# Rescheduled prompt attention units, late mix loads, weight splits and top-k steps across the output-projection and first-expert phase

A Trainium2 kernel in Tile, reviewed for correctness before it was run.

## The reference

~~~python
import math
import jax, jax.numpy as jnp
from jax import lax
import numpy as np
D_MODEL = 1024
BATCH = 1
SEQ = 512
DEPTH = 1
DEC_BATCH = 1
DEC_SEQ = 2048
PAST_LEN = 128
HEAD_DIM = 64
DIFF_HEADS = D_MODEL // (4 * HEAD_DIM)
DIFF_VDIM = 2 * HEAD_DIM
DIFF_WIDTH = DIFF_HEADS * DIFF_VDIM
SWA_HEADS = D_MODEL // (2 * HEAD_DIM)
SWA_KV_HEADS = SWA_HEADS // 4
SWA_GROUP = SWA_HEADS // SWA_KV_HEADS
SWA_WIDTH = SWA_HEADS * HEAD_DIM
MIX_WIDTH = DIFF_WIDTH + SWA_WIDTH
WINDOW = 128
BLOCK = 128
QBLOCK = 128
N_EXPERTS = 16
EXPERT_FF = 1024
CAPACITY_FACTOR = 2
ROPE_THETA = 10000.0
EPS = 1e-6
W_DQ = DIFF_HEADS * 2 * HEAD_DIM
W_DK = DIFF_HEADS * 2 * HEAD_DIM
W_DV = DIFF_WIDTH
W_SQ = SWA_HEADS * HEAD_DIM
W_SK = SWA_KV_HEADS * HEAD_DIM
W_SV = SWA_KV_HEADS * HEAD_DIM
IN_WIDTH = W_DQ + W_DK + W_DV + W_SQ + W_SK + W_SV
kernel_name = "hymba_diff_band_gqa_expert_choice_encoder"
def rmsnorm(x, g):
    xf = x.astype(jnp.float32)
    y = xf * lax.rsqrt(jnp.mean(xf * xf, axis=-1, keepdims=True) + EPS) * g.astype(jnp.float32)
    return y.astype(x.dtype)
def rope(x):
    S, d = x.shape[1], x.shape[-1]
    inv = 1.0 / (ROPE_THETA ** (jnp.arange(0, d, 2, dtype=jnp.float32) / d))
    ang = jnp.arange(S, dtype=jnp.float32)[:, None] * inv[None, :]
    ang = jnp.concatenate([ang, ang], axis=-1)
    shape = (1, S) + (1,) * (x.ndim - 3) + (d,)
    cos = jnp.cos(ang).reshape(shape)
    sin = jnp.sin(ang).reshape(shape)
    xf = x.astype(jnp.float32)
    x1, x2 = xf[..., : d // 2], xf[..., d // 2:]
    rot = jnp.concatenate([-x2, x1], axis=-1)
    return (xf * cos + rot * sin).astype(x.dtype)
def diff_attention(q, k, v, lam):
    B, S, H, _, d = q.shape
    nb = S // QBLOCK
    scale = 1.0 / math.sqrt(d)
    qb = q.reshape(B, nb, QBLOCK, H, 2, d).transpose(1, 0, 2, 3, 4, 5)
    def one_block(qblk):
        s = jnp.einsum('bqhcd,bkhcd->bhcqk', qblk, k).astype(jnp.float32) * scale
        p = jax.nn.softmax(s, axis=-1)
        a = p[:, :, 0] - lam * p[:, :, 1]
        return jnp.einsum('bhqk,bkhe->bqhe', a.astype(v.dtype), v)
    o = lax.map(one_block, qb)
    return o.transpose(1, 0, 2, 3, 4).reshape(B, S, H, v.shape[-1])
def band_gqa_attention(q, k, v, sink):
    B, S, Hkv, G, d = q.shape
    nb = S // BLOCK
    scale = 1.0 / math.sqrt(d)
    pad = ((0, 0), (BLOCK, BLOCK), (0, 0), (0, 0))
    kp = jnp.pad(k, pad)
    vp = jnp.pad(v, pad)
    def bands(t):
        return jnp.concatenate(
            [t[:, i * BLOCK: i * BLOCK + S].reshape(B, nb, BLOCK, Hkv, d) for i in range(3)], axis=2)
    kb, vb = bands(kp), bands(vp)
    qb = q.reshape(B, nb, BLOCK, Hkv, G, d)
    s = jnp.einsum('bnqhgd,bnkhd->bnhgqk', qb, kb).astype(jnp.float32) * scale
    blk = jnp.arange(nb)[:, None, None] * BLOCK
    qpos = blk + jnp.arange(BLOCK)[None, :, None]
    kpos = blk - BLOCK + jnp.arange(3 * BLOCK)[None, None, :]
    valid = (jnp.abs(qpos - kpos) <= WINDOW) & (kpos >= 0) & (kpos < S)
    s = jnp.where(valid[None, :, None, None], s, -1e30)
    sink_col = jnp.broadcast_to(sink.astype(jnp.float32)[None, None, :, :, None, None],
                                s.shape[:-1] + (1,))
    p = jax.nn.softmax(jnp.concatenate([s, sink_col], axis=-1), axis=-1)[..., :-1]
    o = jnp.einsum('bnhgqk,bnkhd->bnqhgd', p.astype(v.dtype), vb)
    return o.reshape(B, S, Hkv * G * d)
def expert_choice_ffn(x, w_router, w_gate, w_up, w_down):
    B, S, D = x.shape
    T = B * S
    C = CAPACITY_FACTOR * T // N_EXPERTS
    xt = x.reshape(T, D)
    aff = jax.nn.softmax(jnp.dot(xt, w_router).astype(jnp.float32), axis=-1)
    gates, idx = lax.top_k(aff.T, C)
    xe = xt[idx]
    h = jax.nn.silu(jnp.einsum('ecd,edf->ecf', xe, w_gate)) * jnp.einsum('ecd,edf->ecf', xe, w_up)
    ye = jnp.einsum('ecf,efd->ecd', h, w_down) * gates[..., None].astype(x.dtype)
    y = jnp.zeros((T, D), x.dtype).at[idx.reshape(-1)].add(ye.reshape(-1, D))
    return y.reshape(B, S, D)
def trunk(x, attn_norm, w_in, diff_q_norm, diff_k_norm, lambda_q1, lambda_k1, lambda_q2, lambda_k2,
          diff_subln, swa_q_norm, swa_k_norm, swa_sink, w_out, ffn_norm, w_router, w_gate, w_up, w_down):
    B, S, _ = x.shape
    offs = np.cumsum([W_DQ, W_DK, W_DV, W_SQ, W_SK]).tolist()
    for l in range(DEPTH):
        lam_init = 0.8 - 0.6 * math.exp(-0.3 * l)
        z = jnp.dot(rmsnorm(x, attn_norm[l]), w_in[l])
        dq, dk, dv, sq, sk, sv = jnp.split(z, offs, axis=-1)
        dq = rope(rmsnorm(dq.reshape(B, S, DIFF_HEADS, 2, HEAD_DIM), diff_q_norm[l]))
        dk = rope(rmsnorm(dk.reshape(B, S, DIFF_HEADS, 2, HEAD_DIM), diff_k_norm[l]))
        dv = dv.reshape(B, S, DIFF_HEADS, DIFF_VDIM)
        lam = (jnp.exp(jnp.sum(lambda_q1[l].astype(jnp.float32) * lambda_k1[l].astype(jnp.float32)))
               - jnp.exp(jnp.sum(lambda_q2[l].astype(jnp.float32) * lambda_k2[l].astype(jnp.float32)))
               + lam_init)
        do = diff_attention(dq, dk, dv, lam)
        do = (rmsnorm(do, diff_subln[l]) * (1.0 - lam_init)).reshape(B, S, DIFF_WIDTH)
        sq = rope(rmsnorm(sq.reshape(B, S, SWA_KV_HEADS, SWA_GROUP, HEAD_DIM), swa_q_norm[l]))
        sk = rope(rmsnorm(sk.reshape(B, S, SWA_KV_HEADS, HEAD_DIM), swa_k_norm[l]))
        sv = sv.reshape(B, S, SWA_KV_HEADS, HEAD_DIM)
        so = band_gqa_attention(sq, sk, sv, swa_sink[l].reshape(SWA_KV_HEADS, SWA_GROUP))
        x = x + jnp.dot(jnp.concatenate([do, so], axis=-1), w_out[l])
        x = x + expert_choice_ffn(rmsnorm(x, ffn_norm[l]), w_router[l], w_gate[l], w_up[l], w_down[l])
    return x
def setup_inputs(seed: int = 0) -> dict:
    key = jax.random.key(seed)
    ks = jax.random.split(key, 24)
    f32 = jnp.float32
    nrm = lambda k, shape, s: jax.random.normal(k, shape, f32) * s
    gain = lambda k, shape: 1.0 + 0.05 * jax.random.normal(k, shape, f32)
    return {
        "x_prompt": nrm(ks[0], (BATCH, SEQ, D_MODEL), 1.0),
        "x_sample": nrm(ks[1], (DEC_BATCH, DEC_SEQ, D_MODEL), 1.0),
        "attn_norm": gain(ks[2], (DEPTH, D_MODEL)),
        "w_in": nrm(ks[3], (DEPTH, D_MODEL, IN_WIDTH), D_MODEL ** -0.5),
        "diff_q_norm": gain(ks[4], (DEPTH, HEAD_DIM)),
        "diff_k_norm": gain(ks[5], (DEPTH, HEAD_DIM)),
        "lambda_q1": nrm(ks[6], (DEPTH, HEAD_DIM), 0.1),
        "lambda_k1": nrm(ks[7], (DEPTH, HEAD_DIM), 0.1),
        "lambda_q2": nrm(ks[8], (DEPTH, HEAD_DIM), 0.1),
        "lambda_k2": nrm(ks[9], (DEPTH, HEAD_DIM), 0.1),
        "diff_subln": gain(ks[10], (DEPTH, DIFF_VDIM)),
        "swa_q_norm": gain(ks[11], (DEPTH, HEAD_DIM)),
        "swa_k_norm": gain(ks[12], (DEPTH, HEAD_DIM)),
        "swa_sink": nrm(ks[13], (DEPTH, SWA_HEADS), 0.5),
        "w_out": nrm(ks[14], (DEPTH, MIX_WIDTH, D_MODEL), MIX_WIDTH ** -0.5),
        "ffn_norm": gain(ks[15], (DEPTH, D_MODEL)),
        "w_router": nrm(ks[16], (DEPTH, D_MODEL, N_EXPERTS), D_MODEL ** -0.5),
        "w_gate": nrm(ks[17], (DEPTH, N_EXPERTS, D_MODEL, EXPERT_FF), D_MODEL ** -0.5),
        "w_up": nrm(ks[18], (DEPTH, N_EXPERTS, D_MODEL, EXPERT_FF), D_MODEL ** -0.5),
        "w_down": nrm(ks[19], (DEPTH, N_EXPERTS, EXPERT_FF, D_MODEL), EXPERT_FF ** -0.5),
    }
def reference(x_prompt, x_sample, attn_norm, w_in, diff_q_norm, diff_k_norm, lambda_q1, lambda_k1,
              lambda_q2, lambda_k2, diff_subln, swa_q_norm, swa_k_norm, swa_sink, w_out, ffn_norm,
              w_router, w_gate, w_up, w_down):
    y_prompt = trunk(x_prompt, attn_norm, w_in, diff_q_norm, diff_k_norm, lambda_q1, lambda_k1,
                     lambda_q2, lambda_k2, diff_subln, swa_q_norm, swa_k_norm, swa_sink, w_out,
                     ffn_norm, w_router, w_gate, w_up, w_down)
    y_sample = trunk(x_sample, attn_norm, w_in, diff_q_norm, diff_k_norm, lambda_q1, lambda_k1,
                     lambda_q2, lambda_k2, diff_subln, swa_q_norm, swa_k_norm, swa_sink, w_out,
                     ffn_norm, w_router, w_gate, w_up, w_down)
    return (y_prompt, y_sample)
_drawn_inputs = setup_inputs
def setup_inputs(seed=0):
    import zlib
    import numpy as np
    out = dict(_drawn_inputs(seed))
    spreads = {}
    factors = {'lambda_q1': 87.24,
     'lambda_k2': 100.924,
     'swa_q_norm': 6.672,
     'swa_k_norm': 8.0,
     'swa_sink': 8.0,
     'lambda_k1': 3.313}
    for name, (base, spread) in spreads.items():
        noise = np.random.default_rng([zlib.crc32(name.encode()), seed]).standard_normal(out[name].shape)
        drawn = base * np.exp(spread * noise) if base else spread * noise
        out[name] = __import__('jax').numpy.asarray(drawn.astype(out[name].dtype))
    for name, factor in factors.items():
        out[name] = (out[name] * factor).astype(out[name].dtype)
    return out
~~~

## The kernel before

This version passed the check below.

Parts that the change does not touch are left out, as marked.

~~~python
import math
from contextlib import ExitStack
import concourse.bass as bass
import concourse.tile as tile
from concourse import mybir
from concourse.masks import make_identity
F32 = mybir.dt.float32
F32R = mybir.dt.float32r
BF = mybir.dt.bfloat16
I32 = mybir.dt.int32
AF = mybir.ActivationFunctionType
OP = mybir.AluOpType
AX = mybir.AxisListType.X
PSUM = bass.MemoryType.PSUM
DRAM = bass.MemoryType.DRAM
P = 128
D = 1024
KD = D // P
HD = 64
NS, NP = 16, 4
NB = NS + NP
T = NB * P
HEADS = 4
E = 16
CS, CP = 256, 64
NTOK = CS + CP
FF = 1024
SCALE = 1.0 / math.sqrt(HD)
EPS = 1e-6
LAM_INIT = 0.8 - 0.6 * math.exp(-0.3 * 0)
NEG = -1e30
class Plan:
# ... lines 33 to 60 left out
    def run(s):
        n = len(s.ops)
        after = [[] for _ in range(n)]
        left = [len(o[4]) for o in s.ops]
        for i, o in enumerate(s.ops):
            for d in o[4]:
                after[d].append(i)
# ... lines 68 to 92 left out
def hybrid_encoder_kernel(tc, a, out_s, out_p):
    nc = tc.nc
    ctx = ExitStack()
    def pool(stack, name, bufs=1, space=None, side=None):
        if space is DRAM:
            return stack.enter_context(tc.tile_pool(name=name, bufs=bufs, space=space))
# ... lines 99 to 101 left out
        return stack.enter_context(tc.tile_pool(name=name, bufs=bufs, reuse_waits="tile", **kw))
    with ctx:
# ... lines 104 to 107 left out
        q_d = dram.tile([HEADS, 2, P, T], F32, name="q_d")
        k_d = dram.tile([HEADS, 2, P, T], F32, name="k_d")
        v_d = dram.tile([T, 512], F32, name="v_d")
        do_d = dram.tile([T, 512], F32, name="do_d")
        so_d = dram.tile([512, T], F32, name="so_d")
        n2s_d = dram.tile([NS * P, D], F32, name="n2s_d")
        n2p_d = dram.tile([NP * P, D], F32, name="n2p_d")
        rstd_all = keep.tile([P, NB], F32, name="rstd_all")
        epsx_all = keep.tile([P, NB], F32, name="epsx_all")
        attn_g = cst.tile([P, KD], F32, name="attn_g")
        ident = cst.tile([P, P], F32, name="ident")
        ones = cst.tile([P, P], BF, name="ones")
        tri = cst.tile([P, P], BF, name="tri")
        nhalf = cst.tile([P, 8], F32, name="nhalf")
        subln8 = cst.tile([P, 2 * HD], F32, name="subln8")
        nsink = cst.tile([P, 8], F32, name="nsink")
        neglam = cst.tile([P, 1], F32, name="neglam")
        iota_s = cst.tile([P, CS], BF, name="iota_s")
        iota_p = cst.tile([P, 2 * CP], BF, name="iota_p")
        pid_i = cst.tile([P, NS], I32, name="pid_i")
        bid_i = cst.tile([P, NS], I32, name="bid_i")
# ... lines 129 to 146 left out
        with ExitStack() as st:
# ... lines 148 to 159 left out
            def load_xr(b):
                xr = xrp.tile([P, KD, P], F32, name="xr")
                nc.sync.dma_start(xr, a["xT"][b])
                return xr
            def x_tiles(p=None):
                return [(p or xsp).tile([P, KD, P], F32R, name=f"x{c}", bufs=1 if p else 2) for c in "hl"]
# ... lines 166 to 170 left out
            def load_xtok(b):
                xt = xtp.tile([P, D], F32, name="xtok", tag="xtok")
                nc.sync.dma_start(xt, a["x"][b * P:(b + 1) * P, :])
                return xt
            def stats(b, xt):
                s = wk.tile([P, 2], F32, name="xstat")
# ... lines 177 to 180 left out
            def load_w(src, h, fine=False):
                raw = wr.tile([P, 4, 512], F32, name="wraw")
# ... lines 183 to 187 left out
            def load_cs():
                cs = []
                for i in range(2):
                    t = xtp.tile([P, NS, HD], F32, name="cs", tag="xtok")
# ... lines 192 to 194 left out
            def load_g(name):
                return bcast_row(wk.tile([P, HD], F32, name="grow"), a[name], HD)
            def rope_table(cs, g, i, eng=nc.vector):
                gc = one.tile([P, NS, HD], F32, name=f"gc{i}")
                gs = one.tile([P, NS, HD], F32, name=f"gs{i}")
# ... lines 200 to 203 left out
            def squares(z, n):
                sq = wk.tile([P, 512], F32, name="sq")
                nc.scalar.activation(sq[:, :n], z, AF.Square)
                return sq
            def rope_1(z, G, tab, b, sq_first=True, eng=nc.gpsimd):
# ... lines 209 to 213 left out
                t1 = (wk.tile([P, 512], F32, name="t1") if G == 8 else smp.tile([P, P], F32, name="t1k", bufs=2))
                t2 = wk.tile([P, 512], F32, name="t2")
# ... lines 216 to 226 left out
            def rope_2(r):
                t1, sq, G, b = r
                n = G * HD
                ss = wk.tile([P, 8], F32, name="ss")
                nc.vector.tensor_reduce(ss[:, :G], sq[:, :n].rearrange("p (g d) -> p g d", d=HD), axis=AX, op=OP.add)
                nc.vector.tensor_scalar(ss[:, :G], ss[:, :G], 1.0 / HD, epsx_all[:, b:b + 1], op0=OP.mult, op1=OP.add)
                f = wk.tile([P, 8], F32, name="f")
# ... lines 234 to 241 left out
            def split_pairs(pk, q, n):
                for h in range(n):
                    nc.tensor.transpose(pk[:, h, :], q[:, h * P:(h + 1) * P], ident)
                hl = wk.tile([P, HEADS, 2, P], F32R, name="hl")
# ... lines 246 to 248 left out
            def store_pairs(dst, q, b):
                pk = ps1.tile([P, HEADS, P], F32, name="pk", tag="pk")
                hl = split_pairs(pk, q, HEADS)
                nc.sync.dma_start(dst[:, :, :, b * P:(b + 1) * P].rearrange("h s p t -> p (h s) t"),
                                  hl.rearrange("p h s t -> p (h s) t").bitcast(F32))
            def zt(tag="z"):
                return ps.tile([P, 512], F32, name=tag, tag=tag)
# ... lines 256 to 262 left out
            def new_w(p, name):
                t = p.tile([P, KD, 2, 512], F32R, name=name)
# ... lines 265 to 273 left out
            jp_i = one.tile([P, P], I32, name="jp_i")
            nc.gpsimd.iota(jp_i, pattern=[[1, P]], base=0, channel_multiplier=-1)
            io_i = one.tile([P, CS], I32, name="io_i", tag="misc")
# ... lines 277 to 279 left out
            Z, R, X = {}, {}, {}
            W = [new_w(wp0, "w0")]
# ... lines 282 to 353 left out
            def consts_1():
# ... lines 355 to 361 left out
                lam = one.tile([P, 4, HD], F32, name="lam", tag="misc")
                for i, n in enumerate(("q1", "k1", "q2", "k2")):
                    bcast_row(lam[:, i], a["lambda_" + n], HD)
                return lam
            def consts_2(lam):
                nc.vector.tensor_scalar(nsink, nsink, -1.0, None, op0=OP.mult)
                nc.vector.tensor_scalar(subln8, subln8, 1.0 - LAM_INIT, None, op0=OP.mult)
                lam_e = one.tile([P, 2], F32, name="lam_e")
# ... lines 370 to 375 left out
            RING = 4
            SQ, SV, SM, RK, RQ, M8, PS, PT, PO, BO = ({} for _ in range(10))
            for b in range(3, NB):
# ... lines 379 to 401 left out
                if end:
# ... lines 403 to 405 left out
                    kv_raw = wr.tile([P, 8, 256], F32, name="kv_raw", tag="wraw")
# ... lines 407 to 425 left out
            w1 = wp1.tile([P, 2 * KD * 512], F32R, name="w1")
# ... lines 427 to 429 left out
            skT = w1[:, 2 * KD * 256:2 * KD * 256 + n].rearrange("p (g s t) -> p g s t", g=2, s=2)
            sq2 = w1[:, 2 * KD * 256 + n:].rearrange("p (h r t) -> p h r t", h=HEADS, r=2)
            def values(b, z):
                v = wk.tile([P, 512], F32, name="vv", tag="vv")
                nc.scalar.activation(v, z, AF.Copy, scale=rstd_all[:, b:b + 1])
                nc.sync.dma_start(v_d[b * P:(b + 1) * P, :], v)
            z0 = zt("bt")
            proj(z0, X[0], wv, 512, lambda k: store_pairs(q_d, R[NB - 1, 0][0], NB - 1) if k == 7 else None)
            for k in range(KD):
                split_k(wkv, kv_raw[:, k, :], k)
# ... lines 440 to 445 left out
            mask3 = smp.tile([P, 3 * P], F32, name="mask3")
# ... lines 447 to 449 left out
            def store_k(b):
                t1, f, G = RK[b]
                kd = smp.tile([P, 2, 2, HD], F32, name="kd", bufs=2)
# ... lines 453 to 455 left out
            def store_k2(b):
                pk = ps1.tile([P, HEADS, P], F32, name="pk", tag="pk")
# ... lines 458 to 469 left out
            def store_qi(b, i):
                half = [slice(r * HD, (r + 1) * HD) for r in range(2)]
                if i == 0:
                    pk = PS[b] = ps1.tile([P, HEADS, P], F32, name="pk", tag="pk")
                    for p in range(HEADS):
                        nc.tensor.transpose(pk[:, p, :], RQ[b][0][:, p * P:(p + 1) * P], ident)
                elif i == 1:
                    SQ[b] = sq2 if b % 2 else smp.tile([P, HEADS, 2, P], F32R, name="sqs", bufs=1)
# ... lines 478 to 488 left out
            def band_s(b, h):
# ... lines 490 to 493 left out
                s = PS[b, h] = ps.tile([P, 3 * P], F32, name="bs")
                nc.tensor.matmul(s[:, :w], SQ[b][:, h, :], skT[:, g, 0, keys], start=True, stop=False)
                nc.tensor.matmul(s[:, :w], SQ[b][:, h, :], skT[:, g, 1, keys], start=False, stop=True)
            def band_m(b, h):
# ... lines 498 to 500 left out
                if h == 0:
                    M8[b] = wk.tile([P, 5, 8], F32, name="m8")
                s = PS.pop((b, h))
                sm = SM[b, h] = smp.tile([P, 3 * P], F32, name="sm", bufs=7)
# ... lines 505 to 528 left out
            def band_t(b, h):
                nk = window(b)[1]
                p = PS[b, h] = ps.tile([P, 3, P], F32, name="bt")
# ... lines 532 to 534 left out
            def band_h(b, h):
                nk = window(b)[1]
                c, i = divmod(h, 2)
                if i == 0:
                    PT[b, c] = ptp.tile([P, 2, 3, 2, P], F32R, name="pt")
# ... lines 540 to 545 left out
            def band_v(b, c):
# ... lines 547 to 549 left out
                if c % 2 == 0:
                    PO[b, g] = ps1.tile([P, 2, 2, P], F32, name="po", tag="po")
# ... lines 552 to 557 left out
            def band_o(b, g, i):
                po = PO[b, g].rearrange("p c i t -> p (c i) t")
                if i == 0:
                    o = BO[b, g] = wk.tile([P, 4, P], F32, name="bo", tag="vv" if b < NB - 1 else "t2")
# ... lines 562 to 568 left out
            def kv_post(b, z):
                r1 = rope_1(z[:, :128], 2, tab_k, b, False)
                v = smp.tile([P, 2, 2, HD], F32R, name="sv", bufs=5)
# ... lines 572 to 592 left out
            def tick(dt):
                clock[0] += dt
                while True:
                    due = [e for e in events if e[2] is not None and e[0] <= clock[0]]
                    if not due:
                        return
                    e = min(due, key=lambda e: e[:2])
                    events[e[1]] = (e[0], e[1], None, None)
                    e[2](*e[3])
            def part_k(b):
                zk = zt()
                proj(zk[:, :256], X[b], wkv, 256, lambda k: tick(1))
                kv = kv_post(b, zk)
                at(3, kv_post2, b, *kv)
                at(14, store_k, b)
                at(22, store_k2, b)
            def part_q(b):
                z = zt()
                proj(z, X[b], wq, 512, lambda k: tick(2))
                r1 = rope_1(z, 8, tab_q, b, False)
                at(10, rope_q, b, r1)
                at(14, lambda: rope_b(RQ[b], nc.gpsimd))
                at(34, store_q, b)
            def part_v(b):
                z = zt()
                proj(z, X[b], wv, 512, lambda k: tick(2))
                values(b, z)
            def band_ops(b, h):
# ... lines 621 to 638 left out
                if h % 4 == 3:
                    ops += [(40, e, d, [po], [o], r, band_o, g, i) for i, (e, d, r) in enumerate(
                        (("act", 0.55, ("vv" if b < NB - 1 else "t2", 2, o)), ("dve", 0.6, None), ("pool", 1.1, None)))]
                return ops
# ... lines 643 to 646 left out
            def drain():
                left = {(f, args) for _, _, f, args in events if f is not None}
                ops = [(40 * b + 5 * h + op[0], b, h, op) for b in range(NB - 3, NB) for h in range(8) for op in band_ops(b, h)]
                pl = Plan()
                for i, (e, d) in enumerate((("pe", 0.45), ("act", 1.0), ("dve", 1.1))):
                    pl.op(0, e, d, store_qi, NB - 1, i, w=[("q", NB - 1)])
                for _, b, h, (_, e, d, r, w, ring, f, *args) in sorted(ops, key=lambda op: op[0]):
                    if b > NB - 3 or (f, (b, *args)) in left:
                        pl.op(8 * b + h, e, d, f, b, *args, r=[*r, (b, "m8")], w=w, ring=ring)
# ... lines 656 to 682 left out
        with ExitStack() as st:
# ... lines 684 to 694 left out
            def load_keys(h):
                k = (kp1 if h % 2 else kp0).tile([P, 2, 2, NS * P], F32R, name="kd")
                load_k(k, k_d[h, :, :, :NS * P].rearrange("s (c d) t -> d c s t", d=HD))
                keys[h] = k
            def load_values(h):
                v = vp.tile([P, NS, P], F32, name="vd")
                nc.sync.dma_start(v, v_d[:NS * P, h * P:(h + 1) * P].rearrange("(b p) d -> p b d", p=P))
                values[h] = v
            def load_queries(h, i):
                q = queries[h, i] = qp.tile([P, 2, 4 * P], F32R, name="qd")
# ... lines 705 to 707 left out
            def load_prompt(h):
                t = pp.tile([P, 6, NP * P], F32R, name="ph")
# ... lines 710 to 714 left out
                v = pp.tile([P, NP, P], F32, name="pv")
                nc.sync.dma_start(v, v_d[NS * P:, h * P:(h + 1) * P].rearrange("(b p) d -> p b d", p=P))
                prompts[h] = k, t[:, 4:], v
            VW = 768
            class Unit:
                small = False
                def __init__(u, n, h, i):
                    u.n, u.h, u.i, u.nb = n, h, i, NP if u.small else NS
                    u.S = {}
                def keys(u, c, hl, k0):
# ... lines 725 to 732 left out
                def q(u, j):
                    c, half = divmod(j, 2)
                    s = u.S[j] = pss.tile([P, 1024], F32, name="s")
                    for jj in range(2):
                        u.qk(s[:, jj * 512:(jj + 1) * 512], c, half * 1024 + jj * 512)
                def m(u, j):
                    if j == 0:
                        u.mx = wk.tile([P, 2, 3], F32, name="cmx")
# ... lines 741 to 744 left out
                def exp(u, j):
                    c, half = divmod(j, 2)
                    if j == 0:
                        u.pr = {}
                        u.sm = wk.tile([P, 2, 2], F32, name="csum")
                    if half == 0:
                        u.pr[c] = pp.tile([P, NS * P], F32, name=f"p{c}", bufs=3 - c)
                    nc.scalar.activation(u.pr[c][:, half * 1024:(half + 1) * 1024], u.S.pop(j), AF.Exp,
                                         bias=u.mx[:, c, 2:], scale=SCALE, accum_out=u.sm[:, c, half:half + 1])
                def sums(u):
                    u.r = wk.tile([P, 2], F32, name="cr")
                    nc.vector.tensor_add(u.r, u.sm[:, :, 0], u.sm[:, :, 1])
                    u.ratio()
                def ratio(u):
                    u.rs = wk.tile([P, 2], F32, name="crs")
# ... lines 760 to 770 left out
                def t(u, g):
                    u.pt = ps1.tile([P, 4, P], F32, name="cpt")
# ... lines 773 to 775 left out
                def tc(u, g):
                    if g == 0:
                        u.aT = pp.tile([P, u.nb, P], F32, name="aT", bufs=2)
                    nc.scalar.activation(u.aT[:, 4 * g:4 * g + 4, :], u.pt, AF.Copy)
                def pv(u, g):
                    if g == 0:
                        u.po = ps1.tile([P, 512], F32, name="cpo")[:, :P]
# ... lines 783 to 785 left out
                def fin(u, i):
                    if i == 0:
                        u.o = wk.tile([P, P], F32, name="co")
                        nc.vector.tensor_scalar(u.o, u.po, u.rs[:, 0:1], None, op0=OP.mult)
                    elif i == 1:
                        u.ss = wk.tile([P, 3], F32, name="css")
                        nc.scalar.activation(wk.tile([P, P], F32, name="csq", bufs=2), u.o, AF.Square,
# ... lines 793 to 802 left out
                def plan(u, pl):
                    k, q = ("k", u.h), ("q", u.h, u.i // 4)
                    op = lambda kind, *a, **kw: pl.op(u.n + TURN[kind], *a, **kw)
                    s, m, p, r = ([(u, x, j) for j in range(4)] for x in "smpr")
                    for c in range(2):
# ... lines 808 to 818 left out
                def plan_out(u, op, v, p):
                    t, a, o, f = (u, "t"), (u, "a"), (u, "o"), (u, "f")
                    for g in range(u.nb // 4):
                        op(f"t{g}", "pe", 0.44, u.t, g, r=p[:1] if g == 0 else p[:2], w=[t], ring=("t", 1, t))
                        op(f"a{g}", "act", 0.5, u.tc, g, r=[t], w=[(a, g)], ring=None if g else ("a", 2, (a, g)))
                        op(f"o{g}", "pe", 0.87, u.pv, g, r=[(a, g), (a, 0), v], w=[o], ring=None if g else ("o", 1, o))
                    for i, (e, d) in enumerate((("dve", 0.27), ("act", 0.3), ("dve", 0.13), ("pool", 0.5), ("dve", 0.27))):
                        op("f", e, d, u.fin, i, r=[o] if i == 0 else [], w=[f])
                    late = u.h == HEADS - 1 and u.i >= u.nb - 4
                    op("f", "pool" if late else "sp", 1.1 if late else 0.1, u.store, late, r=[f], w=[("st", u.n)])
            class Prompt(Unit):
                small = True
                def q(u):
                    u.S = pss.tile([P, 2, 512], F32, name="s", bufs=1)
                    for c in range(2):
                        u.qk(u.S[:, c], c, 0)
                def m(u):
                    u.mx = wk.tile([P, 2], F32, name="pmx")
# ... lines 837 to 842 left out
                def exp(u):
                    u.pr = [pp.tile([P, NP * P], F32, name=f"p{c}") for c in range(2)]
                    u.r = wk.tile([P, 2], F32, name="cr")
# ... lines 846 to 848 left out
                def start(u):
# ... lines 850 to 857 left out
                    at(12, u.pv, 0)
                    for i, dt in enumerate((12, 12, 14, 14, 16)):
                        at(dt, u.fin, i)
                    at(16, u.store, False)
            def load_wo(c, h):
                raw = wo_raw[c, h] = wrw.tile([P, 2048], F32, name="wraw")
                nc.sync.dma_start(raw.rearrange("p (k n) -> p k n", k=4),
                                  a["w_out"].rearrange("(k p) n -> p k n", p=P)[:, 4 * h:4 * h + 4, c * 512:(c + 1) * 512])
            def new_wo(c):
                wo[c] = (kp0, kp1)[c].tile([P, 2, KD, 512], F32R, name="wo", tag="kd")
# ... lines 868 to 874 left out
            def load_mx(b):
                tok = slice(b * P, (b + 1) * P)
                mix = mxp.tile([P, 512], F32, name="mix")
                nc.sync.dma_start(mix, do_d[tok, :])
                mixT = mxp.tile([P, 4, P], F32, name="mixT")
                nc.sync.dma_start(mixT, so_d[:, tok].rearrange("(k p) t -> p k t", p=P))
                return mix, mixT
            def load_res(b):
                xt = mxp.tile([P, D], F32, name="xres")
                nc.sync.dma_start(xt, a["x"][b * P:(b + 1) * P, :])
                H[b] = xt
            def mt_tiles():
                return [mxp.tile([P, KD, P], F32R, name=f"mt{c}") for c in "hl"]
            def first_mx():
                MX[0], MX[1] = load_mx(0), load_mx(1)
                load_res(0)
            def first_t():
                MT[0] = mt_tiles()
                first["t"] = ps1.tile([P, 4, P], F32, name="cpt")
                for k in range(4):
                    nc.tensor.transpose(first["t"][:, k, :], MX[0][0][:, k * P:(k + 1) * P], ident)
            def first_split(i):
                src = first["t"] if i < 2 else MX[0][1]
                hi, lo = (t[:, i // 2 * 4:i // 2 * 4 + 4] for t in MT[0])
                if i % 2 == 0:
# ... lines 900 to 902 left out
            def first_out(k):
                if k == 0:
                    first["o"] = pss.tile([P, 1024], F32, name="s")[:, :512]
                mm3(first["o"], MT[0][0][:, k, :], MT[0][1][:, k, :], wo[0][:, 0, k], wo[0][:, 1, k], k == 0, k == KD - 1)
            def first_add():
                nc.vector.tensor_add(H[0][:, :512], first["o"], H[0][:, :512])
            H, N2, NT_, MT, MX, RT, first = ({} for _ in range(7))
            wo, wo_raw = {}, {}
            TURN = dict(a0=-0.01, a1=-0.49, a2=0.61, a3=0.45, c=-1.42, e0=2.6, e1=2.66, e2=-0.18, e3=-0.49, f=-0.45, m0=0.03, m1=-3.4, m2=3.71, m3=1.29, o0=3.18, o1=1.34, o2=7.13, o3=1.53, q0=0.59, q1=1.65, q2=1.38, q3=-2.66, r=-0.28, t0=2.07, t1=-1.63, t2=1.25, t3=0.21, v=0.48)
# ... lines 912 to 916 left out
            def plan_values(h):
                pl.op(-1, "load", 5, load_values, h, w=[("v", h)], ring=("vd", 2, ("v", h)))
            stream = [(h, i) for h in range(HEADS) for i in range(NS // 4)]
            plan_queries(*stream.pop(0))
            plan_keys(0)
            plan_values(0)
            plan_queries(*stream.pop(0))
            plan_keys(1)
            late = NS * (HEADS - 1)
            for h in range(HEADS):
                for i in range(NS):
                    if h * NS + i == late + NS - 3:
                        pl.op(-1, "load", 2, first_mx, w=["mx"], r=[("st", late + j) for j in range(4)])
                        pl.op(late + NS - 4, "pe", 0.44, first_t, r=["mx"], w=["mt"], ring=("t", 1, "mt"))
                        for j, (e, d) in enumerate((("act", 0.5), ("dve", 0.6), ("act", 0.6), ("pool", 1.25))):
                            pl.op(late + NS - 4, e, d, first_split, j, r=["mx", "mt"] + [("ms", j - 1)] * (j % 2), w=[("ms", j)])
                    Unit(h * NS + i, h, i).plan(pl)
                    if i % 4 == 3 and stream:
                        plan_queries(*stream.pop(0))
                    if i == 3 and h + 1 < HEADS:
                        if h:
                            plan_keys(h + 1)
# ... lines 939 to 952 left out
        affs = keep.tile([P, NS, E], F32, name="affs")
        affp = keep.tile([P, NP, E], F32, name="affp")
        slots = keep.tile([P, NS, E], F32, name="slots")
        slotp = keep.tile([P, NP, E], F32, name="slotp")
        auxs = keep.tile([P, NS, E, 5], BF, name="auxs")
        auxp = keep.tile([P, NP, E, 5], BF, name="auxp")
# ... lines 959 to 962 left out
        Q = nj * E
        affsT = tk.tile([P, NS * P], F32, name="affsT")
        affpT = tk.tile([P, NP * P], F32, name="affpT")
        flags = tk.tile([P, NS * P], mybir.dt.uint8, name="flags")
        steps = tk.tile([P, ni], I32, name="steps")
        same = tk.tile([P, Q], BF, name="same")
        def choose_consts():
            d = wk.tile([P, Q], I32, name="same_i", bufs=1)
# ... lines 971 to 978 left out
        def choose(aff, affT, slot, nb, C, nm):
            wk = tk
            th = wk.tile([P, 1], I32, name="th" + nm, bufs=1)
            cand = wk.tile([P, 1], I32, name="cand" + nm, bufs=1)
            base = wk.tile([P, 1], I32, name="base" + nm, bufs=1)
            r = wk.tile([P, 1], I32, name="r" + nm, bufs=1)
            cnt = wk.tile([P, 1], F32, name="cn" + nm, bufs=1)
            ge = wk.tile([P, 1], BF, name="ge" + nm, bufs=1)
# ... lines 987 to 1006 left out
            thb = wk.tile([P, E], F32, name="thb" + nm, bufs=1)
            nc.vector.tensor_copy(thb, pt[:, :E])
            thb = thb[:, None, :].to_broadcast([P, nb, E])
            m = wk.tile([P, 2, nb, E], BF, name="gteq" + nm, bufs=1)
            nc.vector.tensor_tensor(m[:, 0], aff, thb, op=OP.is_gt)
            nc.vector.tensor_tensor(m[:, 1], aff, thb, op=OP.is_equal)
            cnt = wk.tile([P, E], BF, name="cnt" + nm, bufs=1)
# ... lines 1014 to 1021 left out
            sel = wk.tile([P, 2, nb, E], F32, name="sel" + nm, bufs=1)
# ... lines 1023 to 1029 left out
        def gate_parts(aff, aux, nb, nm):
            r = tk.tile([P, nb, E], F32, name="gres" + nm, bufs=1)
# ... lines 1032 to 1041 left out
        FC = FF // P
# ... lines 1043 to 1051 left out
        def w_load():
            if loaded[0] < len(chunks):
                key, src = chunks[loaded[0]]
                raw = wrw.tile([P, 2048], F32, name="wraw")
# ... lines 1056 to 1058 left out
        def w_split(part=None):
            if raws:
                key, raw = raws[0]
                if not part:
                    split[key] = [wsp.tile([P, 2048], F32R, name=f"w{c}") for c in ("hi", "lo")]
# ... lines 1064 to 1072 left out
        NT = NTOK
# ... lines 1074 to 1076 left out
        def onehot_s(x, b0=0, b1=NS):
            if b0 == 0:
                oh = wrw.tile([P, 2048], F32, name="wraw").bitcast(BF) if x.e == 0 else wkE.tile([P, NS * CS], BF, name="oh", bufs=1)
# ... lines 1080 to 1082 left out
        def onehot_p(x):
            x.ohp = wkE.tile([P, NP, 2 * CP], BF, name="ohp", bufs=1)
            for b in range(NP):
                nc.vector.tensor_scalar(x.ohp[:, b, :], iota_p, slotp[:, b, x.e:x.e + 1], None, op0=OP.is_equal)
        def pick(x, g0, g1):
            e = x.e
            if g0 == 0:
                x.idx = tk.tile([P, 3], I32, name="idx", bufs=3)
                x.gate = tk.tile([P, 3], F32, name="gate", bufs=3)
# ... lines 1092 to 1094 left out
            for gi in range(g0, g1):
                nb = NS if gi < 2 else NP
                for b in range(nb):
                    lhs = x.oh[:, b, gi * P:(gi + 1) * P] if gi < 2 else x.ohp[:, b, :]
# ... lines 1099 to 1101 left out
            ax = tk.tile([P, 3, 5], F32, name="ax", bufs=2)
# ... lines 1103 to 1105 left out
            if x.e == 0 and g0 == 0:
                xs = wrw.tile([P, 2048], F32, name="wraw")
            for gi in range(g0, g1):
                if x.e == 0 and gi < 2:
                    xe = x.xes[gi] = xs[:, gi * D:(gi + 1) * D]
                else:
                    xe = x.xes[gi] = wkE.tile([P, D], F32, name=f"xe{gi}", bufs=1)
# ... lines 1113 to 1115 left out
        X = []
# ... lines 1117 to 1128 left out
        with ExitStack() as st:
# ... lines 1130 to 1132 left out
            def small_ps():
                return ps.tile([P, 512], F32, name="cpo")
            def cnt_ps():
                return ps.tile([P, 2, 512], F32, name="s")[:, 0]
            ffn_g = wp.tile([P, D], F32, name="ffn_g")
            wrr = wp.tile([P, KD, E], F32, name="wrr")
            wrh = tk.tile([P, KD, 2, E], F32R, name="wrh")
            def split_m(mx):
                hi, lo = mt_tiles()
                pt = ps.tile([P, 4, P], F32, name="cpt")
# ... lines 1143 to 1150 left out
            def split_n(b):
                src = N2[b]
                pt = ps.tile([P, KD, P], F32, name="dpt")
                for k in range(KD):
                    nc.tensor.transpose(pt[:, k, :], src[:, k * P:(k + 1) * P], ident)
                hi = wk.tile([P, KD, P], F32R, name="nth", bufs=1)
                lo = wk.tile([P, KD, P], F32R, name="ntl", bufs=1)
# ... lines 1158 to 1161 left out
            def outproj(b, c):
                mh, ml = MT[b]
                cs = slice(c * 512, (c + 1) * 512)
                o = ps.tile([P, 512], F32, name="do", bufs=2)
# ... lines 1166 to 1170 left out
            def norm2(b):
# ... lines 1172 to 1174 left out
                s = wk.tile([P, 3], F32, name="dst")
                n2 = tk.tile([P, D], F32, name="n2")
# ... lines 1177 to 1186 left out
            def router(b, pr=None):
                nh, nl = NT_[b]
                pr = small_ps() if pr is None else pr
                for j, n in enumerate((nh, nl)):
                    for k in range(KD):
                        nc.tensor.matmul(pr[:2 * E, :P], wrh[:, k].rearrange("p s e -> p (s e)"), n[:, k, :],
                                         start=(j == 0 and k == 0), stop=(j == 1 and k == KD - 1))
                lt = tk.tile([2 * E, P], F32, name="lt")
                nc.scalar.activation(lt, pr[:2 * E, :P], AF.Copy)
                RT[b] = pr, lt
            def router_2(b):
# ... lines 1198 to 1200 left out
                lg = tk.tile([P, E], F32, name="lg", bufs=2)
                sm = tk.tile([P, 4], F32, name="dsm", bufs=2)
# ... lines 1203 to 1208 left out
                nc.vector.tensor_scalar(aff[:, r, :], lg, sm[:, 3:4], None, op0=OP.mult)
                many = RT[b] = tk.tile([P, nj, E], F32, name="many", bufs=1)
                nc.vector.tensor_scalar(many, lg[:, None, :].to_broadcast([P, nj, E]), sm[:, 3:4], None, op0=OP.mult)
            def router_3(b, pt=None):
                out, n2d, r, aff = where(b)
                pt = small_ps() if pt is None else pt
                nc.tensor.transpose(pt[:Q, :P], RT.pop(b).rearrange("p j e -> p (j e)"), ident)
                nc.scalar.activation((affsT if b < NS else affpT)[:Q, r * P:(r + 1) * P], pt[:Q, :P], AF.Copy)
            bcast_row(ffn_g, a["ffn_norm"], D)
            nc.sync.dma_start(wrr, a["w_router"].rearrange("(k p) e -> p k e", p=P))
            for h in range(2):
                for k in range(4):
                    split_wo_h(1, h, k)
                    split_wo_l(1, h, k, nc.vector)
            split_w(wrh[:, :, 0, :], wrh[:, :, 1, :], wrr)
            SLOTS = (2, 7, 12, 17), (4, 9, 14), (1, 6, 11, 14, 16, 17)
            gens = []
            def slot():
                if gens:
                    try:
                        next(gens[0])
                    except StopIteration:
                        gens.pop(0)
            for h in range(2):
                load_prompt(h)
            at(40, choose_consts)
            for b in range(NB):
                if b + 2 < NB:
                    MX[b + 2] = load_mx(b + 2)
                if b + 1 < NB:
                    load_res(b + 1)
                if b == 0:
                    for j in range(HEADS * NP):
                        at(14 + 18 * j, lambda j=j: Prompt(0, j // NP, j % NP).start())
                    for h in range(2, HEADS):
                        at(72 * h - 50, load_prompt, h)
                if b == NS + 1:
                    rest.close()
                    wsp = pool(ctx, "wsE", 3, side="right")
                if b >= 1:
                    if slow(b - 1):
                        at(12, split_n, b - 1)
                    t = 15 if slow(b - 1) else 13
                    at(t, router, b - 1)
                    at(t + 2, router_2, b - 1)
                    if b < NS:
                        at(t + 7, router_3, b - 1)
                    if b == NS:
                        gens.append(first_sample(X[0]))
                        parts = gate_parts(affs, auxs, NS, "s")
                        at(17, router_3, b - 1)
                        at(17, slot)
                if b > NS:
                    at(1, router_3, b - 2) if b > NS + 1 else None
                    for t in SLOTS[b - NS - 1]:
                        at(t, slot)
                    at(9, next, parts, None)
                    at(14, next, parts, None)
                if b == 2:
                    at(3, places, auxs, NS)
                    at(9, places, auxp, NP)
                if NS < b < NB - 1:
                    for i in range(4):
                        at(1 + 4 * i, w_split, i)
                if b == 0:
                    tick(8)
                else:
                    outproj(b, 0)
                if b >= 1 and not slow(b - 1):
                    split_n(b - 1)
                tick(1)
                if b + 1 < NB:
                    MT[b + 1] = split_m(MX[b + 1])
                tick(1)
                outproj(b, 1)
                norm2(b)
                if b == 1:
                    w_load()
                    w_load()
# ... lines 1288 to 1291 left out
        def cnt_ps():
            return pst.tile([P, 512], F32, name="cnt")
        with ExitStack() as st:
# ... lines 1295 to 1297 left out
            def new_x(x):
                x.xh = xp.tile([P, KD, NT], F32R, name="xeh")
                x.xl = xp.tile([P, KD, NT], F32R, name="xel")
            def first_turn(x, q):
                if q < 4:
                    pt = ps.tile([P, 2, 2 * P], F32, name="pt0", tag=f"gu{q % 2}")
                    ks, ts = slice(2 * q, 2 * q + 2), slice(0, 2 * P)
                else:
                    pt = ps.tile([P, 4, P], F32, name="pt0", tag="dn")
                    ks, ts = slice(4 * q - 16, 4 * q - 12), slice(2 * P, NT)
                for i, k in enumerate(range(ks.start, ks.stop)):
                    for gi, (t0, n) in enumerate(groups):
                        if ts.start <= t0 < ts.stop:
                            t0 -= ts.start
                            nc.tensor.transpose(pt[:, i, t0:t0 + n], x.xes[gi][:, k * P:(k + 1) * P], ident)
                if q >= 4:
                    if q == 4:
                        x.xp = xp.tile([P, KD, 2 * CP], F32R, name="xp", bufs=1)
                        x.hp = xp.tile([P, KD, 2 * CP], F32R, name="hp", bufs=1)
# ... lines 1317 to 1319 left out
            def turn(x, k):
                if k == 0:
                    new_x(x)
                pt = ps.tile([P, 512], F32, name="pt", bufs=1)
                for gi, (t0, n) in enumerate(groups):
                    nc.tensor.transpose(pt[:, t0:t0 + n], x.xes[gi][:, k * P:(k + 1) * P], ident)
                nc.scalar.activation(x.xh[:, k, :], pt[:, :NT], AF.Copy)
                nc.vector.tensor_sub(x.xl[:, k, :], pt[:, :NT], x.xh[:, k, :].bitcast(F32))
            def gate_up(x, f, n, mid, step):
# ... lines 1329 to 1332 left out
                for s in range(2):
                    p = ps.tile([P, 512], F32, name=f"gu{s}")
# ... lines 1335 to 1340 left out
                hr = wk.tile([P, NT], F32, name="hr")
# ... lines 1342 to 1347 left out
            def gate_up_p(x, f):
                wh, wl = (w.rearrange("p (s k f) -> p k s f", s=2, f=P) for w in split.pop((x.e, f)))
                p = ps.tile([P, 512], F32, name="dn")[:, :2 * P]
# ... lines 1351 to 1353 left out
                x.g = wk.tile([P, 2 * P], F32, name="gup", bufs=1)
                nc.scalar.activation(x.g, p, AF.Copy)
            def gate_up_p2(x, f):
                pt = ps.tile([P, 512], F32, name="pt0", tag="dn")
                for s in range(2):
                    nc.tensor.matmul(pt[:, s * CP:(s + 1) * CP], x.g[:, s * P:(s + 1) * P], fold, start=True, stop=True)
                hr = wk.tile([P, NT], F32, name="hr")[:, :CP]
# ... lines 1361 to 1364 left out
            def down_p(x, half):
                if half == 0:
                    x.yp = tk.tile([P, D], F32, name="n2")
                p = ps.tile([P, 512], F32, name="dn")
                for q in range(2):
                    wh, wl = split.pop((x.e, FC + 2 * half + q))
                    for f in range(4):
                        fs = slice(f * 512, (f + 1) * 512)
                        for i, w in enumerate((wh, wl)):
                            nc.tensor.matmul(p, x.hp[:, 4 * q + f], w[:, fs], start=(q == f == i == 0), stop=(q == 1 and f == 3 and i == 1))
                    w_split()
                    w_load()
                nc.vector.tensor_scalar(x.yp[:, half * 512:(half + 1) * 512], p, x.gate[:, 2:3], None, op0=OP.mult)
            def down(x, half, ngr=3, step=lambda: None):
                ws = [split.pop((x.e, FC + 2 * half + q)) for q in range(2)]
                if half == 0:
                    x.ys = [wk.tile([P, D], F32, name=f"y{gi}", bufs=1) for gi in range(ngr)]
                for gi in range(ngr):
                    p = ps.tile([P, 512], F32, name="dn")
# ... lines 1384 to 1394 left out
                    if gi != 1 or ngr == 2:
                        w_split()
                        w_load()
                    nc.vector.tensor_scalar(x.ys[gi][:, half * 512:(half + 1) * 512], p, x.gate[:, gi:gi + 1], None, op0=OP.mult)
# ... lines 1399 to 1407 left out
            def last_block(x, y):
                b = NB - 1
                hi, lo = (xp.tile([P, KD, NT], F32R, name=n)[:, :, :P] for n in ("xeh", "xel"))
                for g in range(2):
                    pt = ps.tile([P, 4, P], F32, name="pt0", tag="dn")
# ... lines 1413 to 1416 left out
                router_3(b - 1, ps.tile([P, 512], F32, name="pt", bufs=1))
                yield
                router(b, ps.tile([P, 512], F32, name="pt", bufs=1))
                yield
                router_2(b)
                for _ in gate_parts(affp, auxp, NP, "p"):
                    pass
                router_3(b, ps.tile([P, 512], F32, name="pt", bufs=1))
                yield
                yield from choose(affp, affpT, slotp, NP, CP, "p")
                onehot_p(x)
                onehot_s(y)
# ... lines 1429 to 1437 left out
                yield
                pick(y, 2, 3)
                yield
                yield
                yield
                for k in range(KD):
                    turn(y, k)
                    yield
            def new_h(x):
                x.hh = xp.tile([P, KD, NT + CP], F32R, name="hh", bufs=1)
                x.hl = xp.tile([P, KD, 2 * P], F32R, name="hl", bufs=1)
            x, y = X[:2]
            fold = wk.tile([P, CP], F32, name="fold", bufs=1)
            nc.vector.tensor_add(fold, ident[:, :CP], ident[:, CP:])
            lb = last_block(x, y)
            next(lb)
            new_x(x)
            for q in range(4):
                first_turn(x, q)
            w_load()
            w_load()
            new_h(x)
            for f in range(FC):
                for t in (4, 12):
                    at(t, next, lb, None)
                for i in range(4):
                    at(2 + 4 * i, w_split, i)
                at(15, w_load)
                gate_up(x, f, 2 * P, lambda: None, lambda: tick(1))
            for half in range(2):
                for t in range(2, 33, 5):
                    at(t, next, lb, None)
                down(x, half, 2, lambda: tick(2))
            for _ in lb:
                pass
            scatter_s(x)
            for e in range(1, E):
# ... lines 1475 to 1477 left out
                for f in range(FC):
                    def mid():
                        if y is not None and f >= 4:
                            turn(y, 2 * (f - 4))
                        w_split()
                        w_load()
                        if y is not None and f == 0:
                            onehot_s(y)
                            onehot_p(y)
                        if y is not None and f == 2:
                            pick(y, 0, 3)
                    gate_up(x, f, NT, mid, lambda: None)
                    if e == 1:
                        if f:
# ... lines 1492 to 1495 left out
                    if e == 1:
                        w_split()
                        w_load()
                for half in range(2):
# ... lines 1500 to 1508 left out
_OUTS = [((NP * P, D), "float32"), ((NS * P, D), "float32")]
# ... lines 1510 to 1532 left out
def kernel(**inputs):
# ... lines 1534 to 1538 left out
    aps = {n: nc.dram_tensor(n, x.shape, mybir.dt.from_np(x.dtype), kind="ExternalInput").ap()
           for n, x in arrays.items()}
    outs = [nc.dram_tensor(f"out_{i}_dram", s, mybir.dt.from_np(np.dtype(d)), kind="ExternalOutput").ap()
            for i, (s, d) in enumerate(_OUTS)]
    with tile.TileContext(nc) as tc:
        hybrid_encoder_kernel(tc, aps, outs[1], outs[0])
# ... lines 1545 to 1548 left out
~~~

## The change

The prompt attention units that run beneath the output projection are spread out to one every 22 ticks. The third and fourth blocks of the last two heads are moved into the slack near the end. Mix loads for the last two token blocks are issued by timed events, once their attention outputs have been stored. The pools that the prompt units hold close one block later, the first weight splits are packed into that block, and the selection steps are re-spaced. The last block's router then runs as an upfront burst before the first expert's transposes.

~~~diff
--- before.py
+++ after.py
@@ -1220,9 +1220,9 @@
                 for k in range(4):
                     split_wo_h(1, h, k)
                     split_wo_l(1, h, k, nc.vector)
             split_w(wrh[:, :, 0, :], wrh[:, :, 1, :], wrr)
-            SLOTS = (2, 7, 12, 17), (4, 9, 14), (1, 6, 11, 14, 16, 17)
+            SLOTS = (4, 9, 14), (2, 7, 12), (1, 5, 10, 15, 17)
             gens = []
             def slot():
                 if gens:
                     try:
@@ -1231,19 +1231,28 @@
                         gens.pop(0)
             for h in range(2):
                 load_prompt(h)
             at(40, choose_consts)
+            def start_prompt(h, i):
+                Prompt(0, h, i).start()
+            def late_mx(b):
+                MX[b] = load_mx(b)
             for b in range(NB):
-                if b + 2 < NB:
-                    MX[b + 2] = load_mx(b + 2)
+                if b + 2 < NB - 2:
+                    late_mx(b + 2)
                 if b + 1 < NB:
                     load_res(b + 1)
                 if b == 0:
-                    for j in range(HEADS * NP):
-                        at(14 + 18 * j, lambda j=j: Prompt(0, j // NP, j % NP).start())
-                    for h in range(2, HEADS):
-                        at(72 * h - 50, load_prompt, h)
-                if b == NS + 1:
+                    units = [(h, i) for h in range(HEADS) for i in range(NP if h < 2 else 2)]
+                    for j, (h, i) in enumerate(units):
+                        at(14 + 22 * j, start_prompt, h, i)
+                    for h, t in ((2, 100), (3, 188)):
+                        at(t, load_prompt, h)
+                    for (h, i), t in zip(((2, 2), (3, 2), (2, 3), (3, 3)), (276, 283, 292, 301)):
+                        at(t, start_prompt, h, i)
+                    at(301, late_mx, NB - 2)
+                    at(319, late_mx, NB - 1)
+                if b == NS + 2:
                     rest.close()
                     wsp = pool(ctx, "wsE", 3, side="right")
                 if b >= 1:
                     if slow(b - 1):
@@ -1266,11 +1275,11 @@
                     at(14, next, parts, None)
                 if b == 2:
                     at(3, places, auxs, NS)
                     at(9, places, auxp, NP)
-                if NS < b < NB - 1:
-                    for i in range(4):
-                        at(1 + 4 * i, w_split, i)
+                if b == NS + 2:
+                    for i in range(8):
+                        at(1 + 2 * i, w_split, i % 4)
                 if b == 0:
                     tick(8)
                 else:
                     outproj(b, 0)
@@ -1449,9 +1458,10 @@
             x, y = X[:2]
             fold = wk.tile([P, CP], F32, name="fold", bufs=1)
             nc.vector.tensor_add(fold, ident[:, :CP], ident[:, CP:])
             lb = last_block(x, y)
-            next(lb)
+            for _ in range(3):
+                next(lb)
             new_x(x)
             for q in range(4):
                 first_turn(x, q)
             w_load()
~~~

## The check

The check is the build for the chip, then a run in the instruction-level simulator with its race detector on. The run must end, and the outputs must be finite and agree with the reference within bounds. The ways it can end:

A. it passes
B. a data race: two accesses to the same memory (SBUF, PSUM or DRAM) that nothing orders, a PSUM bank conflict among them
C. a semaphore race: a wait that different increments can meet, or an increment or clear that is not ordered with a wait and can change what the wait sees
D. deadlock or hang: instructions wait on each other for ever, whether the build finds the cycle, the simulator stops, or the run times out
E. NaN or inf turns up in an output or on the way
F. wrong values: finite, but they differ from the reference by more than the check allows
G. a read of memory that was never written or still holds another tile's data, or an access out of bounds
H. the build refuses the kernel: no space, an operand or instruction that the hardware rules do not allow, or a check of the builder such as low-precision accumulation
I. the chip stops the program with an error

## The review, before the run

The order of calls in Python decides which store a load of `do_d` depends on. A load traced before a store becomes a write-after-read edge, and the load gets whatever is there. The main question is therefore whether every `u.store` fires before the `load_mx` of its block.

**Clock.** One trip of `for b in range(NB)` has two `outproj` calls and two `tick(1)`. Block 0 replaces the first `outproj` by `tick(8)`. The body of `outproj` is not shown, but eight k steps at one tick each give 18 ticks a block. The old spacing `14 + 18 * j`, the old `72 * h - 50` and slot times up to 17 all agree with that. Block b starts at 18b. A prompt unit stores at its start plus 16 (`at(16, u.store, False)`).

**Old order.** Units (3,0) to (3,3) start at 230, 248, 266 and 284 and store at 246, 264, 282 and 300. Loads of MX[16..19] fall at 252, 270, 288 and 306. Each has six ticks of margin.

**New order.** `units` has 4+4+2+2 = 12 entries, started at `14 + 22 * j`.
- MX[16]: (3,0) is j=10, starts at 234 and stores at 250. The load is at block 14, tick 252. Safe by two ticks.
- MX[17]: (3,1) is j=11, starts at 256 and stores at 272. `if b + 2 < NB - 2: late_mx(b + 2)` still includes 17, so the load is traced at the start of block 15, tick 270. **That is two ticks before the store.**
- MX[18]: (2,2) at 276 and (3,2) at 283 store by 299. The load is at 301. Safe.
- MX[19]: (2,3) at 292 and (3,3) at 301 store by 317. The load is at 319. Safe.

Block 17 of `do_d` is thus read whole (`do_d[tok, :]`, 512 columns) before head 3 has written columns 384 to 511. Nothing else writes those bytes. The later store waits for the load, so this is ordered and is no race. The read meets the simulator's NaN fill for 128 tokens by 128 columns.

What is loaded feeds `split_m(MX[17])`, `outproj(17, ·)`, the residual H[17], the norm, and `affp` for prompt block 1. That path leads to `out_p`.

This early load deserves the least trust. Only a block longer than 18 ticks would rescue it.

**Checked and found safe.**
- `load_prompt(2)` at 100 follows the `pv` of (0,3) at 92. `load_prompt(3)` at 188 follows the `pv` of (1,3) at 180. Heads 2 and 3 then stay resident to the end.
- `split_m(MX[18])` and `split_m(MX[19])` run near ticks 315 and 333, after their loads at 301 and 319.
- `rest.close()` at block 18 is tick 324, after the last prompt store at 317. `wsp` is opened there and first used at 325.
- Eight `w_split` parts with `i % 4` at 1, 3, …, 15 finish two chunks in block 18, the same two as before.
- The last four units overlap by seven to nine ticks. Shared tags such as "s", "cpt" and "p0" may make a later unit wait, but no earlier unit depends on a later one, so no cycle is visible. `first_sample` at tick 305 shares "s" in the same way.
- PSUM bank collisions (the Trainium skill, "PSUM — Partial Sum Buffer": two engines on one bank and quadrant raise an error) stay guarded, because Tile adds its waits from the new order of calls, and no tile shape or access pattern changes.
- Three `next(lb)` run the last router and its gate parts before `new_x(x)`. Their inputs, `N2[19]` and `affp`, are complete when they are read. The later `next, lb, None` calls tolerate exhaustion and `for _ in lb` drains the rest.
- Twelve selection slots replace fourteen. Any leftover must be drained in the four hidden lines after the loop, which is a small risk.

Numerics, dtypes and shapes are untouched. The remaining doubt is the label. The cause is a read of DRAM that was never written, and the symptom under NaN fill is a non-finite value.

Chances: A 0.12, B 0.03, C 0.01, D 0.04, E 0.42, F 0.03, G 0.31, H 0.03, I 0.01.

Forecast: E.

## The result

The version deadlocked.

~~~text
DeadlockException: Deadlock detected!
Tile cpo_15865 (needed by I-15866, InstMatmult from kernel.py::785) is waiting for a slot of tag 'cpo' (without tag= or offset=, a tile's tag is its name) of pool 'psD' (bufs=1); all of that tag's slots are held by cpo_15836.
If the tiles on a line above must be live at the same time, raise bufs= for their tag or give some of them another tag.
  line 1553, in kernel: with tile.TileContext(nc) as tc:
~~~

## The repair

A later version passed the same check. Against the failing version:

~~~diff
--- before.py
+++ after.py
@@ -1238,20 +1238,21 @@
                 MX[b] = load_mx(b)
             for b in range(NB):
                 if b + 2 < NB - 2:
                     late_mx(b + 2)
                 if b + 1 < NB:
                     load_res(b + 1)
                 if b == 0:
                     units = [(h, i) for h in range(HEADS) for i in range(NP if h < 2 else 2)]
                     for j, (h, i) in enumerate(units):
-                        at(14 + 22 * j, start_prompt, h, i)
-                    for h, t in ((2, 100), (3, 188)):
+                        t = 14 + 21 * j
+                        at(t + 3 if t % 18 in (1, 2, 3) else t, start_prompt, h, i)
+                    for h, t in ((2, 98), (3, 182)):
                         at(t, load_prompt, h)
                     for (h, i), t in zip(((2, 2), (3, 2), (2, 3), (3, 3)), (276, 283, 292, 301)):
                         at(t, start_prompt, h, i)
                     at(301, late_mx, NB - 2)
                     at(319, late_mx, NB - 1)
                 if b == NS + 2:
                     rest.close()
                     wsp = pool(ctx, "wsE", 3, side="right")
                 if b >= 1:
~~~

## Why

The failing resource is the PSUM tag `cpo` of pool `psD`, which has one slot. Two of its users in this phase matter here. `router` opens a tile through `small_ps()` (`name="cpo"`). A prompt unit opens one in `pv`: `u.po = ps1.tile([P, 512], F32, name="cpo")[:, :P]`. The tool places the waiting matmul at kernel.py::785, the last line of `pv`, and names `psD`, so `ps1` must be that pool here.

`router` does not finish with its tile. It stores it in `RT[b] = pr, lt`, and `router_2` runs two ticks later. `at(t, router, b - 1)` and `at(t + 2, router_2, b - 1)` have t = 13, or 15 where `slow(b - 1)` holds. The body of `router_2` that would use `pr` is left out, but keeping `pr` in `RT` points to a later access.

A block has 18 ticks, which the repair's `t % 18` supports. The unit's `pv` fires 12 ticks after its start.

- Before the change, starts were `14 + 18 * j`, so every `pv` fell on tick 8 of a block, clear of the router.
- After it, starts are `14 + 22 * j`. Their ticks within a block are 14, 0, 4, 8, 12, 16, 2, 6, 10, 14, 0, 4. Entry j = 6, unit (1, 2), starts at 146, and its `pv` fires at 158, tick 14 of block 8.
- There `router(7)` fires at tick 13 and `router_2(7)` at 15, unless block 7 is slow. Entries 2 and 11 put `pv` on tick 16, which falls inside the window only in a slow block. So does the late unit (2, 3), whose `pv` fires at 304, tick 16 of block 16; the repair leaves that one where it is.

In code order, the holder comes first (the router's tile), then the waiter (the tile of `pv`), then `router_2`. The waiter needs the single slot. The holder gives it up only after its last accessor, which is written after the waiter. The build found that this never resolves.

The tool does not print the holder's line, but the numbers fit. Holder and waiter are 29 apart, and a `router` call has 16 matmuls, the `lt` tile and a copy in that span. `router_3` opens and drains its tile in one event. A unit's own tile is read by `fin` 0 at the same tick as `pv`.

In the repair, the deciding line is `at(t + 3 if t % 18 in (1, 2, 3) else t, start_prompt, h, i)`. It keeps `pv` off ticks 13, 14 and 15. Spacing 21 alone would put j = 2 and j = 8 (starts 56 and 182) on tick 14 again (not run). With the shift, the twelve `pv` ticks are 8, 11, 17, 17, 2, 5 and the same six again. At tick 17 of a slow block, `router_2` has the earlier event index and goes first.

This truly changes the code order, so it cures the schedule and does not merely silence the check. The one-slot tag is still shared, and its safety rests on tick numbers and event order.

Moving the `load_prompt` times to 98 and 182 follows the new spacing and does not touch `cpo`. Spacing 21 has another effect: unit (3, 1) now stores at 261, before MX[17] is loaded at 270. With 22 it stored at 272. That early load was a second hazard by the same arithmetic, but no run reached it.

Not settled: which trip the tool hit, what `slow` returns, and why the scheduler could not run `router_2` ahead of the blocked matmul.

## On a chip

The build refused the program, so nothing shown ran on a chip. If this order were emitted with its waits, the Trainium skill's page "TensorE: Matmul & The Clock Gate" says matmuls stay in program order. If `router_2`'s left-out lines need TensorE before their last access of `pr`, the `pv` matmul would block that later work while waiting for it, and the core would hang.

## The review in hindsight

The review missed the fault and gave D a chance of 0.04. The step that went wrong is: "Shared tags such as "s", "cpt" and "p0" may make a later unit wait, but no earlier unit depends on a later one, so no cycle is visible." It weighed prompt units against each other and against `first_sample`, not against the router, and left `cpo` out of the list.

`small_ps` is printed with `name="cpo"`, `pv` with the same name, and `router` ends with `RT[b] = pr, lt`. Those lines point to a tile held open between two timed events. They do not show that `ps` and `ps1` are one pool; that follows from the tool message. The review had already derived 18 ticks a block. Taking `26 + 22 * j` modulo 18 against the window 13 to 15 gives 14 at j = 6, before any run.

Its forecast of E rested on the MX[17] load at tick 270 against the store at 272. That arithmetic agrees with the repair's modulus, and the repair's spacing removes the hazard. It was not the first failure, and no run shows what it would have produced.

## What to carry to other kernels

When a change moves timed events, list every tag with few slots (here one) that those events share with other event streams, not only with their own kind. For each tile kept open from one event to a later one, treat the ticks between as a closed window. Compute every other opener's tick modulo the period against it. Events at fixed times outside the period need the same comparison. A period that used to match the block length can hide such windows, and a new spacing can walk into them.
